# Synchronisation of the modulation accumulator: zero fill, ring loads, accumulating steps and the final reduction

A Trainium2 kernel in raw Bass, reviewed for correctness before it was run.

## The reference

~~~python
import math
import jax, jax.numpy as jnp
from jax import lax
import numpy as np
D_MODEL = 1024
BATCH = 1
SEQ = 256
DEPTH = 2
N_MIXERS = 2
N_META = 16
GDN_HEADS = 8
GDN_HEAD_DIM = 128
GDN_WIDTH = GDN_HEADS * GDN_HEAD_DIM
GDN_CONV = 4
CHUNK = 64
META_PAD = (-N_META) % CHUNK
SC_WIDTH = D_MODEL
SC_CONV = 3
D_FF = 2816
FFN_CONV = 3
N_LAYERS_A = (DEPTH + 1) // 2
N_LAYERS_B = DEPTH // 2
ALPHA = (2.0 * DEPTH) ** 0.25
BETA_INIT = (8.0 * DEPTH) ** -0.25
LN_EPS = 1e-5
RMS_EPS = 1e-6
L2_EPS = 1e-6
def causal_dwconv(x, w):
    width, ch = w.shape
    return lax.conv_general_dilated(
        x, w[:, None, :].astype(x.dtype), window_strides=(1,), padding=[(width - 1, 0)],
        dimension_numbers=("NWC", "WIO", "NWC"), feature_group_count=ch)
def layer_norm(x, g, b):
    xf = x.astype(jnp.float32)
    mu = jnp.mean(xf, axis=-1, keepdims=True)
    var = jnp.mean(jnp.square(xf - mu), axis=-1, keepdims=True)
    y = (xf - mu) * lax.rsqrt(var + LN_EPS) * g.astype(jnp.float32) + b.astype(jnp.float32)
    return y.astype(x.dtype)
def l2norm(x):
    return x * lax.rsqrt(jnp.sum(x * x, axis=-1, keepdims=True) + L2_EPS)
def chunk_gated_delta_rule(q, k, v, g, beta):
    bsz, t_len, h, dk = q.shape
    n = t_len // CHUNK
    def to_chunks(t):
        return jnp.transpose(t.reshape(bsz, n, CHUNK, h, -1), (0, 3, 1, 2, 4))
    q, k, v = to_chunks(q), to_chunks(k), to_chunks(v)
    g = jnp.transpose(g.reshape(bsz, n, CHUNK, h), (0, 3, 1, 2))
    beta = jnp.transpose(beta.reshape(bsz, n, CHUNK, h), (0, 3, 1, 2))
    g = jnp.cumsum(g, axis=-1)
    causal = jnp.tril(jnp.ones((CHUNK, CHUNK), dtype=bool))
    strict = jnp.tril(jnp.ones((CHUNK, CHUNK), dtype=bool), -1)
    decay = jnp.exp(jnp.where(causal, g[..., :, None] - g[..., None, :], -jnp.inf))
    k_beta = k * beta[..., None]
    v_beta = v * beta[..., None]
    m = jnp.where(strict, jnp.einsum("bhnid,bhnjd->bhnij", k_beta, k) * decay, 0.0)
    a_mat = jnp.eye(CHUNK, dtype=q.dtype) + m
    u = lax.linalg.triangular_solve(a_mat, v_beta, left_side=True, lower=True)
    w = lax.linalg.triangular_solve(a_mat, k_beta * jnp.exp(g)[..., None], left_side=True, lower=True)
    qk = jnp.einsum("bhnid,bhnjd->bhnij", q, k) * decay
    q_g = q * jnp.exp(g)[..., None]
    g_last = g[..., -1]
    k_dec = k * jnp.exp(g_last[..., None] - g)[..., None]
    def step(state, inp):
        qg_i, kd_i, u_i, w_i, qk_i, gl_i = inp
        v_new = u_i - jnp.einsum("bhcd,bhde->bhce", w_i, state)
        o_i = jnp.einsum("bhcd,bhde->bhce", qg_i, state) + jnp.einsum("bhij,bhje->bhie", qk_i, v_new)
        state = state * jnp.exp(gl_i)[..., None, None] + jnp.einsum("bhcd,bhce->bhde", kd_i, v_new)
        return state, o_i
    xs = tuple(jnp.moveaxis(t, 2, 0) for t in (q_g, k_dec, u, w, qk, g_last))
    state0 = jnp.zeros((bsz, h, dk, v.shape[-1]), dtype=q.dtype)
    _, o = lax.scan(step, state0, xs)
    return jnp.transpose(o, (1, 0, 3, 2, 4)).reshape(bsz, t_len, h, -1)
def gated_deltanet(h, w_in, conv_w, a_log, dt_bias, norm_w, w_out):
    bsz, seq_len, _ = h.shape
    proj = h @ w_in
    qkv, z, b_raw, a_raw = jnp.split(
        proj, [3 * GDN_WIDTH, 4 * GDN_WIDTH, 4 * GDN_WIDTH + GDN_HEADS], axis=-1)
    qkv = jax.nn.silu(causal_dwconv(qkv, conv_w))
    q, k, v = [t.reshape(bsz, seq_len, GDN_HEADS, GDN_HEAD_DIM).astype(jnp.float32)
               for t in jnp.split(qkv, 3, axis=-1)]
    q = l2norm(q) * (GDN_HEAD_DIM ** -0.5)
    k = l2norm(k)
    beta = jax.nn.sigmoid(b_raw.astype(jnp.float32))
    g = -jnp.exp(a_log.astype(jnp.float32)) * jax.nn.softplus(
        a_raw.astype(jnp.float32) + dt_bias.astype(jnp.float32))
    pad4 = ((0, 0), (META_PAD, 0), (0, 0), (0, 0))
    pad3 = ((0, 0), (META_PAD, 0), (0, 0))
    o = chunk_gated_delta_rule(jnp.pad(q, pad4), jnp.pad(k, pad4), jnp.pad(v, pad4),
                               jnp.pad(g, pad3), jnp.pad(beta, pad3))[:, META_PAD:]
    o = o * lax.rsqrt(jnp.mean(o * o, axis=-1, keepdims=True) + RMS_EPS) * norm_w.astype(jnp.float32)
    o = o * jax.nn.silu(z.reshape(bsz, seq_len, GDN_HEADS, GDN_HEAD_DIM).astype(jnp.float32))
    return o.reshape(bsz, seq_len, GDN_WIDTH).astype(h.dtype) @ w_out
def short_conv_mixer(h, w_in, conv_w, w_out):
    b_gate, c_gate, xv = jnp.split(h @ w_in, 3, axis=-1)
    u = causal_dwconv(c_gate * xv, conv_w)
    return (b_gate * u) @ w_out
def conv_ffn(h, w_up, conv_w, w_down):
    u, gate = jnp.split(h @ w_up, 2, axis=-1)
    u = causal_dwconv(u, conv_w)
    return (jax.nn.silu(u) * gate) @ w_down
def first_inputs(seed: int = 0) -> dict:
    key = jax.random.key(seed)
    ks = iter(jax.random.split(key, 32))
    f32 = jnp.float32
    def nrm(shape, scale):
        return jax.random.normal(next(ks), shape, f32) * scale
    a_in_cols = 4 * GDN_WIDTH + 2 * GDN_HEADS
    dt = jnp.exp(jax.random.uniform(next(ks), (N_LAYERS_A, GDN_HEADS), f32,
                                    math.log(1e-3), math.log(1e-1)))
    return {
        "x": nrm((BATCH, SEQ, D_MODEL), 1.0),
        "meta": nrm((N_META, D_MODEL), 1.0),
        "a_w_in": nrm((N_LAYERS_A, D_MODEL, a_in_cols), D_MODEL ** -0.5),
        "a_conv": nrm((N_LAYERS_A, GDN_CONV, 3 * GDN_WIDTH), GDN_CONV ** -0.5),
        "a_log": jnp.log(jax.random.uniform(next(ks), (N_LAYERS_A, GDN_HEADS), f32, 1.0, 16.0)),
        "a_dt_bias": dt + jnp.log(-jnp.expm1(-dt)),
        "a_norm": 1.0 + nrm((N_LAYERS_A, GDN_HEAD_DIM), 0.02),
        "a_w_out": nrm((N_LAYERS_A, GDN_WIDTH, D_MODEL), BETA_INIT * GDN_WIDTH ** -0.5),
        "b_w_in": nrm((N_LAYERS_B, D_MODEL, 3 * SC_WIDTH), D_MODEL ** -0.5),
        "b_conv": nrm((N_LAYERS_B, SC_CONV, SC_WIDTH), SC_CONV ** -0.5),
        "b_w_out": nrm((N_LAYERS_B, SC_WIDTH, D_MODEL), BETA_INIT * SC_WIDTH ** -0.5),
        "ln_mix_g": 1.0 + nrm((DEPTH, D_MODEL), 0.02),
        "ln_mix_b": nrm((DEPTH, D_MODEL), 0.02),
        "ffn_w_up": nrm((DEPTH, D_MODEL, 2 * D_FF), D_MODEL ** -0.5),
        "ffn_conv": nrm((DEPTH, FFN_CONV, D_FF), FFN_CONV ** -0.5),
        "ffn_w_down": nrm((DEPTH, D_FF, D_MODEL), BETA_INIT * D_FF ** -0.5),
        "ln_ffn_g": 1.0 + nrm((DEPTH, D_MODEL), 0.02),
        "ln_ffn_b": nrm((DEPTH, D_MODEL), 0.02),
    }
def first_block(x, meta, a_w_in, a_conv, a_log, a_dt_bias, a_norm, a_w_out,
              b_w_in, b_conv, b_w_out, ln_mix_g, ln_mix_b,
              ffn_w_up, ffn_conv, ffn_w_down, ln_ffn_g, ln_ffn_b):
    bsz = x.shape[0]
    h = jnp.concatenate(
        [jnp.broadcast_to(meta.astype(x.dtype)[None], (bsz, N_META, D_MODEL)), x], axis=1)
    for i in range(DEPTH):
        j = i // N_MIXERS
        if i % N_MIXERS == 0:
            mix = gated_deltanet(h, a_w_in[j], a_conv[j], a_log[j], a_dt_bias[j], a_norm[j], a_w_out[j])
        else:
            mix = short_conv_mixer(h, b_w_in[j], b_conv[j], b_w_out[j])
        h = layer_norm(ALPHA * h + mix, ln_mix_g[i], ln_mix_b[i])
        h = layer_norm(ALPHA * h + conv_ffn(h, ffn_w_up[i], ffn_conv[i], ffn_w_down[i]),
                       ln_ffn_g[i], ln_ffn_b[i])
    return h[:, N_META:]
DEPTH_2 = 1
FOURIER_GROUPS = 4
FOURIER_WIDTH = D_MODEL // 2
FOURIER_GROUP_DIM = FOURIER_WIDTH // FOURIER_GROUPS
MLA_HEADS = 8
QK_NOPE_DIM = 64
QK_ROPE_DIM = 32
V_HEAD_DIM = (D_MODEL // 2) // MLA_HEADS
Q_LORA_RANK = 384
KV_LORA_RANK = 256
Q_BLOCK = 128
ROPE_THETA = 10000.0
NORM_EPS = 1e-6
N_ADA = 9
W_IN_COLS = FOURIER_WIDTH + Q_LORA_RANK + KV_LORA_RANK + QK_ROPE_DIM + 2 * D_MODEL
SPLIT_1 = FOURIER_WIDTH
SPLIT_2 = SPLIT_1 + Q_LORA_RANK
SPLIT_3 = SPLIT_2 + KV_LORA_RANK
SPLIT_4 = SPLIT_3 + QK_ROPE_DIM
def rms_norm(x, g):
    x32 = x.astype(jnp.float32)
    y = x32 * lax.rsqrt(jnp.mean(x32 * x32, axis=-1, keepdims=True) + NORM_EPS)
    return (y * g.astype(jnp.float32)).astype(x.dtype)
def modulate(h, shift, scale):
    return h * (1 + scale[:, None, :]) + shift[:, None, :]
def swiglu(h, w_gate, w_up, w_down):
    return (jax.nn.silu(h @ w_gate) * (h @ w_up)) @ w_down
def rope_tables(positions):
    half = QK_ROPE_DIM // 2
    inv_freq = 1.0 / (ROPE_THETA ** (jnp.arange(half, dtype=jnp.float32) * 2.0 / QK_ROPE_DIM))
    ang = positions.astype(jnp.float32)[..., None] * inv_freq
    return jnp.cos(ang), jnp.sin(ang)
def apply_rope(x, cos, sin):
    x32 = x.astype(jnp.float32)
    x1, x2 = jnp.split(x32, 2, axis=-1)
    out = jnp.concatenate([x1 * cos - x2 * sin, x2 * cos + x1 * sin], axis=-1)
    return out.astype(x.dtype)
def fourier_mix(u):
    b, s, _ = u.shape
    ug = u.reshape(b, s, FOURIER_GROUPS, FOURIER_GROUP_DIM).astype(jnp.float32)
    f = jnp.fft.fft2(ug, axes=(1, 3), norm="ortho").real
    return f.reshape(b, s, FOURIER_WIDTH).astype(u.dtype)
def mla_attention(q_lat, kv_lat, k_rope, positions, q_norm, w_q_up, kv_norm, w_kv_up):
    b, s, _ = q_lat.shape
    q = (rms_norm(q_lat, q_norm) @ w_q_up).reshape(b, s, MLA_HEADS, QK_NOPE_DIM + QK_ROPE_DIM)
    kv = (rms_norm(kv_lat, kv_norm) @ w_kv_up).reshape(b, s, MLA_HEADS, QK_NOPE_DIM + V_HEAD_DIM)
    q_nope, q_rot = q[..., :QK_NOPE_DIM], q[..., QK_NOPE_DIM:]
    k_nope, v = kv[..., :QK_NOPE_DIM], kv[..., QK_NOPE_DIM:]
    cos, sin = rope_tables(positions)
    q_rot = apply_rope(q_rot, cos[:, :, None, :], sin[:, :, None, :])
    k_rot = apply_rope(k_rope, cos, sin)
    sm_scale = (QK_NOPE_DIM + QK_ROPE_DIM) ** -0.5
    q_nope = q_nope * sm_scale
    q_rot = q_rot * sm_scale
    n_blk = s // Q_BLOCK
    qn_b = q_nope.reshape(b, n_blk, Q_BLOCK, MLA_HEADS, QK_NOPE_DIM).transpose(1, 0, 2, 3, 4)
    qr_b = q_rot.reshape(b, n_blk, Q_BLOCK, MLA_HEADS, QK_ROPE_DIM).transpose(1, 0, 2, 3, 4)
    def attend(blk):
        qn_i, qr_i = blk
        scores = (jnp.einsum('bqhd,bkhd->bhqk', qn_i, k_nope)
                  + jnp.einsum('bqhr,bkr->bhqk', qr_i, k_rot))
        p = jax.nn.softmax(scores.astype(jnp.float32), axis=-1).astype(v.dtype)
        return jnp.einsum('bhqk,bkhd->bqhd', p, v)
    o = lax.map(attend, (qn_b, qr_b))
    return o.transpose(1, 0, 2, 3, 4).reshape(b, s, MLA_HEADS * V_HEAD_DIM)
def second_inputs(seed: int = 0) -> dict:
    key = jax.random.key(seed)
    ks = jax.random.split(key, 24)
    f32 = jnp.float32
    def w(k, shape, fan_in, gain=1.0):
        return (jax.random.normal(k, shape, f32) * (gain * fan_in ** -0.5)).astype(f32)
    def gain(k, shape):
        return 1.0 + 0.02 * jax.random.normal(k, shape, f32)
    L, D = DEPTH_2, D_MODEL
    x = jax.random.normal(ks[0], (BATCH, SEQ, D), f32)
    c = jax.random.normal(ks[1], (BATCH, D), f32)
    offs = jax.random.randint(ks[2], (BATCH, 1), 0, 1024, dtype=jnp.int32)
    positions = (offs + jnp.arange(SEQ, dtype=jnp.int32)[None, :]).astype(jnp.int32)
    return {
        "x": x,
        "c": c,
        "positions": positions,
        "ada_w": w(ks[3], (L, D, N_ADA * D), D, 0.2),
        "ada_b": 0.02 * jax.random.normal(ks[4], (L, N_ADA * D), f32),
        "ffn1_norm": gain(ks[5], (L, D)),
        "ffn1_w_gate": w(ks[6], (L, D, D_FF), D),
        "ffn1_w_up": w(ks[7], (L, D, D_FF), D),
        "ffn1_w_down": w(ks[8], (L, D_FF, D), D_FF),
        "mix_norm": gain(ks[9], (L, D)),
        "w_in": w(ks[10], (L, D, W_IN_COLS), D),
        "q_norm": gain(ks[11], (L, Q_LORA_RANK)),
        "w_q_up": w(ks[12], (L, Q_LORA_RANK, MLA_HEADS * (QK_NOPE_DIM + QK_ROPE_DIM)), Q_LORA_RANK),
        "kv_norm": gain(ks[13], (L, KV_LORA_RANK)),
        "w_kv_up": w(ks[14], (L, KV_LORA_RANK, MLA_HEADS * (QK_NOPE_DIM + V_HEAD_DIM)), KV_LORA_RANK),
        "w_fourier_out": w(ks[15], (L, FOURIER_WIDTH, D), FOURIER_WIDTH),
        "w_mla_out": w(ks[16], (L, MLA_HEADS * V_HEAD_DIM, D), MLA_HEADS * V_HEAD_DIM),
        "w_out": w(ks[17], (L, D, D), D),
        "ffn2_norm": gain(ks[18], (L, D)),
        "ffn2_w_gate": w(ks[19], (L, D, D_FF), D),
        "ffn2_w_up": w(ks[20], (L, D, D_FF), D),
        "ffn2_w_down": w(ks[21], (L, D_FF, D), D_FF),
        "final_norm": gain(ks[22], (D,)),
    }
def second_block(x, c, positions, ada_w, ada_b, ffn1_norm, ffn1_w_gate, ffn1_w_up, ffn1_w_down,
              mix_norm, w_in, q_norm, w_q_up, kv_norm, w_kv_up, w_fourier_out, w_mla_out, w_out,
              ffn2_norm, ffn2_w_gate, ffn2_w_up, ffn2_w_down, final_norm):
    c_act = jax.nn.silu(c)
    for l in range(DEPTH_2):
        mod = c_act @ ada_w[l] + ada_b[l]
        (sh1, sc1, g1, sh2, sc2, g2, sh3, sc3, g3) = jnp.split(mod, N_ADA, axis=-1)
        h = modulate(rms_norm(x, ffn1_norm[l]), sh1, sc1)
        x = x + 0.5 * g1[:, None, :] * swiglu(h, ffn1_w_gate[l], ffn1_w_up[l], ffn1_w_down[l])
        h = modulate(rms_norm(x, mix_norm[l]), sh2, sc2)
        z = h @ w_in[l]
        u_f, q_lat, kv_lat, k_rope, gate_logits = jnp.split(
            z, [SPLIT_1, SPLIT_2, SPLIT_3, SPLIT_4], axis=-1)
        y_a = fourier_mix(u_f) @ w_fourier_out[l]
        y_b = mla_attention(q_lat, kv_lat, k_rope, positions, q_norm[l], w_q_up[l],
                            kv_norm[l], w_kv_up[l]) @ w_mla_out[l]
        gate_a, gate_b = jnp.split(jax.nn.sigmoid(gate_logits), 2, axis=-1)
        y = (gate_a * y_a + gate_b * y_b) @ w_out[l]
        x = x + g2[:, None, :] * y
        h = modulate(rms_norm(x, ffn2_norm[l]), sh3, sc3)
        x = x + 0.5 * g3[:, None, :] * swiglu(h, ffn2_w_gate[l], ffn2_w_up[l], ffn2_w_down[l])
    return rms_norm(x, final_norm)
def setup_inputs(seed=0):
    out = dict(first_inputs(seed))
    for name, value in second_inputs(seed + 1).items():
        if name != "x":
            out[name + "_2"] = value
    return out
def reference(
    x, meta, a_w_in, a_conv, a_log, a_dt_bias, a_norm, a_w_out, b_w_in, b_conv, b_w_out,
    ln_mix_g, ln_mix_b, ffn_w_up, ffn_conv, ffn_w_down, ln_ffn_g, ln_ffn_b, c_2, positions_2,
    ada_w_2, ada_b_2, ffn1_norm_2, ffn1_w_gate_2, ffn1_w_up_2, ffn1_w_down_2, mix_norm_2,
    w_in_2, q_norm_2, w_q_up_2, kv_norm_2, w_kv_up_2, w_fourier_out_2, w_mla_out_2, w_out_2,
    ffn2_norm_2, ffn2_w_gate_2, ffn2_w_up_2, ffn2_w_down_2, final_norm_2,
):
    x = first_block(
        x, meta, a_w_in, a_conv, a_log, a_dt_bias, a_norm, a_w_out, b_w_in, b_conv, b_w_out,
        ln_mix_g, ln_mix_b, ffn_w_up, ffn_conv, ffn_w_down, ln_ffn_g, ln_ffn_b,
    )
    return second_block(
        x, c_2, positions_2, ada_w_2, ada_b_2, ffn1_norm_2, ffn1_w_gate_2, ffn1_w_up_2,
        ffn1_w_down_2, mix_norm_2, w_in_2, q_norm_2, w_q_up_2, kv_norm_2, w_kv_up_2,
        w_fourier_out_2, w_mla_out_2, w_out_2, ffn2_norm_2, ffn2_w_gate_2, ffn2_w_up_2,
        ffn2_w_down_2, final_norm_2,
    )
_drawn_inputs = setup_inputs
def setup_inputs(seed=0):
    import zlib
    import numpy as np
    out = dict(_drawn_inputs(seed))
    spreads = {}
    factors = {'a_norm': 8.0,
     'ada_b_2': 4.644,
     'ffn1_norm_2': 8.0,
     'mix_norm_2': 8.0,
     'q_norm_2': 8.0,
     'w_q_up_2': 8.0,
     'kv_norm_2': 8.0,
     'w_kv_up_2': 4.573,
     'w_mla_out_2': 4.599,
     'ffn2_norm_2': 64.0,
     'final_norm_2': 8.847}
    for name, (base, spread) in spreads.items():
        noise = np.random.default_rng([zlib.crc32(name.encode()), seed]).standard_normal(out[name].shape)
        drawn = base * np.exp(spread * noise) if base else spread * noise
        out[name] = __import__('jax').numpy.asarray(drawn.astype(out[name].dtype))
    for name, factor in factors.items():
        out[name] = (out[name] * factor).astype(out[name].dtype)
    return out
~~~

## The kernel before

This version passed the check below.

Parts that the change does not touch are left out, as marked.

~~~python
from contextlib import ExitStack
import numpy as np
import concourse.bass as bass
from concourse import mybir
F32 = mybir.dt.float32
F32R = mybir.dt.float32r
I32 = mybir.dt.int32
ALU = mybir.AluOpType
ACT = mybir.ActivationFunctionType
AX = mybir.AxisListType
P = 128
D = 1024
KT = D // P
SEQ = 256
META = 16
TOK = SEQ + META
D_FF = 2816
FT = D_FF // P
HEADS = 8
NBLK = 2 * HEADS + 1
MB = NBLK - 1
GROUPS = [(0, 4), (4, 4), (8, 4), (12, 4), (16, 1)]
ALPHA = (2.0 * 2) ** 0.25
LN_EPS, RMS_EPS, L2_EPS, NORM_EPS = 1e-5, 1e-6, 1e-6, 1e-6
SM_SCALE = 96 ** -0.5
PI_IN = float(np.nextafter(np.float32(np.pi), np.float32(0)))
TWO_PI = (6.28125, 0.0019350051879882812, 3.019916050e-7)
LEVELS = 7
N_A = 262
N_F0 = 260
N_B = 258
N_F1 = 256
SLOTS = 4
SLOT_BLOCKS = FT // 2
AHEAD = SLOTS
# ... lines 36 to 49 left out
PHASES = plan()
PH = {p.name: p for p in PHASES}
UNITS = PHASES[-1].first + PHASES[-1].units
BLOCKS_AFTER = {p.name: q.blocks for p, q in zip(PHASES, PHASES[1:])}
ADA_OPS = 9 * KT
ADA_AT = {"up0": 0, "down0": FT, "b_cx": FT + 16, "b_gate": FT + 24, "up1": FT + 28}
CONV_AT = {"up0": 0, "b_cx": FT, "up1": FT + KT}
GATE_AT = {"up0": 0, "up1": FT, "up2": 2 * FT, "up3": 3 * FT}
HID_AT = {"up0": 0, "b_gate": FT, "up1": FT + KT, "up2": 2 * FT + KT, "up3": 3 * FT + KT}
RHS_AT = {"x": 0, "gdn": 8, "ln0": 16, "ln1": 24, "ln2": 32, "rms0": 40, "rms1": 48, "rms2": 56}
C_IDENT, C_MEAN, C_ONES, C_CAUSAL, C_CAUSAL_META, C_SAME_META, C_LEVEL = range(7)
N_CONST = C_LEVEL + LEVELS
# ... lines 62 to 66 left out
V_ACONV = _place(24 * 4)
V_FCONV = _place(2 * FT * 3)
V_BCONV = _place(KT * 3)
V_LN = _place(8 * KT)
V_ANORM = _place(1)
V_ALOG = _place(NBLK)
V_DT = _place(NBLK)
V_HEAD = _place(HEADS)
V_C = _place(KT)
V_ADAB = _place(9 * KT)
V_NORM = _place(4 * KT)
V_QN = _place(3)
V_KVN = _place(2)
V_INVF = _place(1)
V_SIGN = _place(1)
N_VEC = _at
def build(nc, io):
    ctx = ExitStack()
    with ctx:
        sem = lambda name: ctx.enter_context(nc.semaphore(name))
# ... lines 87 to 90 left out
        def new(name, shape, dt=F32):
            size = int(np.prod(shape[1:])) * 4
            spot[0] += (size + 31) // 32 * 32
            return at(name, shape, dt, spot[0] - (size + 31) // 32 * 32)
# ... lines 95 to 107 left out
        alo = new("alo", [P, FT, N_F0], F32R)
        acc = new("acc", [P, 9, D])
        ring_at = spot[0]
        ring = new("ring", [P, 2, D])
# ... lines 112 to 126 left out
        ex = new("ex", [P, NBLK, P])
        ca = new("ca", [P, NBLK, P])
        gu = new("gu", [P, NBLK, P])
        st = new("st", [P, HEADS, P])
        assert spot[0] <= ring_at
        ktm = at("ktm", [P, NBLK, P], F32, hhi_at)
        vtm = at("vtm", [P, NBLK, P], F32, hlo_at)
        ot = at("ot", [P, NBLK, P], F32, xb_at)
        rr = at("rr", [P, HEADS, P], F32, ring_at)
        vn = at("vn", [P, HEADS, P], F32, ring_at + HEADS * P * 4)
        wab = at("wab", [P, KT, 2 * HEADS], F32, ring_at)
        xrep = at("xrep", [P, KT, P], F32, ring_at + 1024)
        spot[0] = arena
        krot = new("krot", [P, SEQ])
        lat = new("lat", [P, 5, SEQ])
        uf = new("uf", [P, 4, SEQ])
        dft = new("dft", [P, 5, SEQ])
        gates = new("gates", [P, 16, SEQ])
        lhi = new("lhi", [P, 5, SEQ], F32R)
        llo = new("llo", [P, 5, SEQ], F32R)
        qt = new("qt", [P, HEADS, SEQ])
        kt_ = new("kt", [P, HEADS, SEQ])
        vt = new("vt", [P, 2, 512])
        pf_at = spot[0]
        pf = new("pf", [P, 2, 4, SEQ])
        rot = at("rot", [P, HEADS, SEQ], F32, pf_at)
        lsq = at("lsq", [P, 5, SEQ], F32, spot[0])
        fhi = new("fhi", [P, 4, SEQ], F32R)
        flo = new("flo", [P, 4, SEQ], F32R)
        assert spot[0] <= ring_at, (spot[0], ring_at)
        spot[0] = arena + SEQ * 4
        ohi = new("ohi", [P, 4, SEQ], F32R)
        olo = new("olo", [P, 4, SEQ], F32R)
        pr = at("pr", [P, 2, 2, SEQ], F32, ring_at)
        pt = at("pt", [P, 2, 2, SEQ], F32, ring_at + 4 * SEQ * 4)
        outb = at("outb", [P, KT, SEQ], F32, arena)
        cs = at("cs", [P, 2, SEQ], F32, small_end)
        pos = at("pos", [P, SEQ], I32, small_end)
        ps = [ctx.enter_context(nc.psum_tensor(f"ps{i}", [P, 512], F32)) for i in range(8)]
        raw_loaded = [sem(f"raw_loaded{s}") for s in range(SLOTS)]
        hi_split = sem("hi_split")
        lo_split = sem("lo_split")
        unit_done = sem("unit_done")
        tiles_read = sem("tiles_read")
        ld_x, ld_small, ld_cm, ld_ada = sem("ld_x"), sem("ld_small"), sem("ld_cm"), [sem("ld_ada0"), sem("ld_ada1")]
        ada_done = sem("ada_done")
        acc_zero = sem("acc_zero")
        rhs_hi, rhs_ready = sem("rhs_hi"), sem("rhs_ready")
        a_tap, a_conv = sem("a_tap"), sem("a_conv")
        f_tap, f_conv, f_gate, hid_hi, hid_ready = sem("f_tap"), sem("f_conv"), sem("f_gate"), sem("hid_hi"), sem("hid_ready")
        mean_mm, xc_ready, sq_ready, var_mm, y_ready, hf_ready = (sem(n) for n in ("mean_mm", "xc_ready", "sq_ready", "var_mm", "y_ready", "hf_ready"))
        dve_step, act_step = sem("dve_step"), sem("act_step")
        out_done = sem("out_done")
        ident = cm[:, C_IDENT, :]
        ones = cm[:, C_ONES, :]
        def v1(i):
            return vec[:, i:i + 1] if isinstance(i, int) else vec[:, bass.ds(i, 1)]
        xrep_ready, mm_gate, g_dve, g_act, gl_ready, mm_cum = (sem(n) for n in ("xrep_ready", "mm_gate", "g_dve", "g_act", "gl_ready", "mm_cum"))
        sq_gdn, mm_norm, cols_ready, d_diff, d_exp, m_ready = (sem(n) for n in ("sq_gdn", "mm_norm", "cols_ready", "d_diff", "d_exp", "m_ready"))
        mm_gb, mm_cb, mm_tr, tr_read, mm_x, x_ready, mm_y, tu_ready = (sem(n) for n in ("mm_gb", "mm_cb", "mm_tr", "tr_read", "mm_x", "x_ready", "mm_y", "tu_ready"))
        mm_v0, v0_read, vm_ready, mm_s0, mm_o0, s_ready = (sem(n) for n in ("mm_v0", "v0_read", "vm_ready", "mm_s0", "mm_o0", "s_ready"))
        mm_ks, r_ready, mm_vn, vn_ready, mm_ds, mm_o, o_read, og_ready = (sem(n) for n in ("mm_ks", "r_ready", "mm_vn", "vn_ready", "mm_ds", "mm_o", "o_read", "og_ready"))
        mods_mm, mods_ready, ls_sq, lat_mm, lat_y, lat_f, lat_hi, lat_ready = (sem(n) for n in ("mods_mm", "mods_ready", "ls_sq", "lat_mm", "lat_y", "lat_f", "lat_hi", "lat_ready"))
        four1, pf_ready, four2, f_hi, f_ready = (sem(n) for n in ("four1", "pf_ready", "four2", "f_hi", "f_ready"))
        q_mm, q_read, k_mm, k_read, v_mm, v_read = (sem(n) for n in ("q_mm", "q_read", "k_mm", "k_read", "v_mm", "v_read"))
        rope_ready, s_mm, m_ready2, p_exp, p_ready, t_mm, t_read, o_mm, o_hi, o_ready = (sem(n) for n in ("rope_ready", "s_mm", "m_ready2", "p_exp", "p_ready", "t_mm", "t_read", "o_mm", "o_hi", "o_ready"))
        ld_rope, ld_dft, ang_ready, cs_ready, y_hi, y_lo = (sem(n) for n in ("ld_rope", "ld_dft", "ang_ready", "cs_ready", "y_hi", "y_lo"))
        c_ready, b_tap = sem("c_ready"), sem("b_tap")
        ogb = at("ogb", [P, HEADS, N_A], F32, arena)
        def S_(i):
            return small[:, i * NBLK:(i + 1) * NBLK]
        def split_hi(act, t, s, blocks):
            if not blocks:
                return
            act.wait_ge(raw_loaded[s], t * 16 + 16)
            if not isinstance(t, int) or t:
                act.wait_ge(unit_done, t * SLOTS + (s + 1 - SLOTS))
            nc.scalar.activation(whi[:, s, 0:blocks * P], raw[:, s, 0:blocks * P], ACT.Copy).then_inc(hi_split, 1)
        def split_lo(dve, t, s, blocks):
            if not blocks:
                return
            dve.wait_ge(hi_split, t * SLOTS + (s + 1))
            nc.vector.tensor_tensor(wlo[:, s, 0:blocks * P], raw[:, s, 0:blocks * P],
                                    whi[:, s, 0:blocks * P], ALU.subtract).then_inc(lo_split, 1)
        def steps(eng, phase, body):
            t0, n = phase.first // SLOTS, phase.units // SLOTS
            after = BLOCKS_AFTER.get(phase.name, 0)
            whole = n if after == phase.blocks else n - 1
            with eng.Fori(0, whole) as i:
                body(i + t0, i, phase.blocks)
            if whole < n:
                body(n - 1 + t0, n - 1, after)
        def col(i):
            return vec[:, bass.ds(i, 1)]
        def bcast(row, n):
            return row.unsqueeze(1).to_broadcast([P, n, row.shape[-1]])
        class Steps:
            def __init__(self, eng, s):
                self.eng, self.s, self.n = eng, s, 0
            def __call__(self, instruction):
                instruction.then_inc(self.s, 1)
                self.n += 1
                return self.n
            def after(self, n=None):
                self.eng.wait_ge(self.s, self.n if n is None else n)
        block = ctx.enter_context(nc.Block())
        @block.sync
        def _(sp):
            for k in range(KT):
                sp.dma_start(hf[:, k, :], io["x"][:, k, :]).then_inc(ld_x, 16)
            sp.dma_start(wab[:], io["w_ab"]).then_inc(ld_small, 16)
            sp.dma_start(vec[:], io["vec"]).then_inc(ld_small, 16)
            sp.dma_start(pos[64:96, :], io["pos"]).then_inc(ld_rope, 16)
            def load(p, t, i):
                for s in range(SLOTS):
                    if not isinstance(t, int) or t:
                        sp.wait_ge(lo_split, t * SLOTS + (s + 1 - SLOTS))
                    sp.dma_start(raw[:, s, 0:p.blocks * P], io["w_" + p.name][i * SLOTS + s]).then_inc(raw_loaded[s], 16)
            for p in PHASES:
                t0, n = p.first // SLOTS, p.units // SLOTS
                begin = 0
                if p.first == 0:
                    load(p, 0, 0)
                    sp.dma_start(cm[:], io["cm"]).then_inc(ld_cm, 16)
                    begin = 1
                with sp.Fori(begin, n) as i:
                    load(p, i + t0, i)
            for m in range(KT):
                sp.wait_ge(hf_ready, 7 * KT + m + 1)
                sp.dma_start(io["out"][:, m, :], outb[:, m, :]).then_inc(out_done, 16)
            sp.wait_ge(out_done, 16 * KT)
        @block.gpsimd
        def _(pool):
            pool.wait_ge(tiles_read, 4 + PH["up0"].first)
            nc.gpsimd.memset(acc[:], 0.0).then_inc(acc_zero, 1)
            for o in range(2):
                pool.dma_start(ring[:, o, :], io["ada_w"][o]).then_inc(ld_ada[o], 16)
            with pool.Fori(1, ADA_OPS // 2) as i:
                for o in range(2):
                    pool.wait_ge(ada_done, i * 2 + (o - 1))
                    pool.dma_start(ring[:, o, :], io["ada_w"][i * 2 + o]).then_inc(ld_ada[o], 16)
            pool.wait_ge(tiles_read, SLOTS + PH["mix"].first)
            pool.dma_start(dft[:], io["dft"]).then_inc(ld_dft, 16)
        @block.scalar
        def _(act):
            mine = Steps(act, act_step)
            def rhs_round(version, k, src, n):
                nc.scalar.activation(hhi[:, k, 0:n], src, ACT.Copy).then_inc(rhs_hi, 1)
            act.wait_ge(ld_small, 32)
            for k in range(KT):
                act.wait_ge(ld_x, 16 * KT)
                rhs_round("x", k, hf[:, k, :], TOK)
            for s in range(SLOTS):
                split_hi(act, 0, s, KT)
            act.wait_ge(g_dve, 1)
            nc.scalar.activation(S_(4), S_(3), ACT.Exp, scale=-1.0).then_inc(g_act, 1)
            nc.scalar.activation(S_(5), S_(1), ACT.Exp, scale=-1.0).then_inc(g_act, 1)
            nc.scalar.activation(S_(6), vec[:, V_ALOG:V_ALOG + NBLK], ACT.Exp).then_inc(g_act, 1)
            act.wait_ge(g_act, 1)
            nc.scalar.activation(S_(4), S_(4), ACT.Ln, bias=1.0).then_inc(g_act, 1)
            act.wait_ge(g_dve, 2)
            nc.scalar.activation(S_(9), S_(7), ACT.Exp).then_inc(g_act, 1)
            nc.scalar.activation(S_(10), S_(10), ACT.Exp).then_inc(g_act, 1)
            nc.scalar.activation(S_(11), S_(8), ACT.Exp).then_inc(g_act, 1)
            def a_kvq(t, i, blocks):
                for s in range(SLOTS):
                    u = i * SLOTS + s
                    act.wait_ge(unit_done, u + 1)
                    nc.scalar.activation(tb[:, s % 2, :], ps[s][:, 0:TOK], ACT.Copy,
                                         scale=col(u * 4 + (V_ACONV + 3))).then_inc(a_tap, 1)
                    split_hi(act, t + 1, s, blocks)
                    act.wait_ge(a_conv, u * 3 + 3)
                    nc.scalar.activation(kvq[:, bass.ds(u * 256, 256)], tb[:, s % 2, META:TOK], ACT.Silu)
                    nc.scalar.activation(kvqm[:, bass.ds(u * META, META)], tb[:, s % 2, 0:META],
                                         ACT.Silu).then_inc(tiles_read, 1)
            with act.Fori(0, 6) as i:
                a_kvq(i, i, KT)
            with act.Fori(6, 8) as i:
                for s in range(SLOTS):
                    act.wait_ge(unit_done, i * SLOTS + (s + 1))
                    nc.scalar.activation(zs[:, i * SLOTS + (s - 24), :], ps[s][:, TOK - N_A:TOK], ACT.Silu).then_inc(tiles_read, 1)
                    split_hi(act, i + 1, s, KT)
            nc.scalar.activation(ex[:, 0:MB, :], kvq[:, 0:MB * P].rearrange("p (b t) -> p b t", t=P), ACT.Square)
            nc.scalar.activation(ex[:, MB, :], kvqm[:, 0:P], ACT.Square).then_inc(sq_gdn, 1)
            nc.scalar.activation(ca[:, 0:MB, :], kvq[:, 16 * 256:24 * 256].rearrange("p (b t) -> p b t", t=P), ACT.Square)
            nc.scalar.activation(ca[:, MB, :], kvqm[:, 2 * P:3 * P], ACT.Square).then_inc(sq_gdn, 1)
# ... lines 313 to 350 left out
            def act_hidden(name, n, taps=None):
                def body(t, i, blocks):
                    for p in range(2):
                        s0, s1 = 2 * p, 2 * p + 1
                        j = i * 2 + p
                        act.wait_ge(unit_done, t * SLOTS + (s0 + 1))
                        if taps is not None:
                            c = j + CONV_AT[name]
                            nc.scalar.activation(tb[:, p, 0:n], ps[s0][:, 0:n], ACT.Copy, scale=col(j * 3 + taps)).then_inc(f_tap, 1)
# ... lines 360 to 409 left out
            MIX = PH["mix"]
# ... lines 411 to 509 left out
        def _(dve):
# ... lines 511 to 625 left out
                last = nc.vector.tensor_scalar(rr[:, h, :], ps[0][:, 0:P], vec[:, V_HEAD + h:V_HEAD + h + 1], None, ALU.mult)
            last.then_inc(vm_ready, 1)
            for c in range(2):
                for q in range(2):
                    r = 2 * c + q
                    dve.wait_ge(mm_ks, r + 1)
                    for j in range(4):
                        h = 4 * q + j
                        b = 2 * h + c
                        last = nc.vector.scalar_tensor_tensor(rr[:, h, :], ps[q][:, j * P:(j + 1) * P], S_(16)[:, b:b + 1],
                                                              vtm[:, b, :], ALU.mult, ALU.add)
                    last.then_inc(r_ready, 1)
                if c == 0:
                    for q in range(2):
                        dve.wait_ge(mm_ds, q + 1)
                        dve.wait_ge(mm_o, q + 1)
                        for j in range(4):
                            h = 4 * q + j
                            last = nc.vector.scalar_tensor_tensor(st[:, h, :], st[:, h, :], S_(11)[:, 2 * h:2 * h + 1],
                                                                  ps[4 + q][:, j * P:(j + 1) * P], ALU.mult, ALU.add)
                        last.then_inc(s_ready, 1)
            dve.wait_ge(mm_norm, 2)
            nn = small[:, 320:320 + NBLK]
            step(nc.vector.tensor_scalar(nn, ps[7][:, 0:NBLK], 1.0 / P, RMS_EPS, ALU.mult, ALU.add))
            rsqrt(small[:, 360:360 + NBLK], nn, NBLK, small[:, 400:400 + NBLK])
            step(nc.vector.tensor_scalar(S_(12), small[:, 360:360 + NBLK], 1.0, None, ALU.mult))
            mine(nc.vector.memset(small[:, 319:320], 0.0))
            nc.vector.memset(small[:, 318:319], 0.0).then_inc(cols_ready, 1)
            for g in (4, 0, 1, 2, 3):
                b0, n = GROUPS[g]
                dve.wait_ge(mm_gb, len(GROUPS) + (1 if g == 4 else g + 2))
                step(nc.vector.tensor_tensor(bn[:, b0:b0 + n, :], ot[:, b0:b0 + n, :],
                                             ps[[1, 2, 3, 4, 0][g]][:, 0:n * P].rearrange("p (b t) -> p b t", t=P), ALU.mult))
                if g == 4:
                    step(nc.vector.scalar_tensor_tensor(
                        ogb[:, :, 0:6], bn[:, MB, :].rearrange("p (h t) -> p h t", t=META)[:, :, META - 6:META],
                        col(V_ANORM), zs[:, :, 0:6], ALU.mult, ALU.mult))
                else:
                    for h in (2 * g, 2 * g + 1):
                        nc.vector.scalar_tensor_tensor(
                            ogb[:, h, 6:N_A].rearrange("p (c t) -> p c t", t=P), bn[:, 2 * h:2 * h + 2, :], col(V_ANORM),
                            zs[:, h, 6:N_A].rearrange("p (c t) -> p c t", t=P), ALU.mult, ALU.mult).then_inc(og_ready, 1)
            for h in range(HEADS):
                rhs_rest("gdn", h, ogb[:, h, :], N_A)
            def dve_ada(o, r):
                dve.wait_ge(ld_ada[r], (o // 2) * 16 + 16)
                if not isinstance(o, int) or o:
                    dve.wait_ge(ada_done, o)
                a_ = acc[:, o // KT, :] if isinstance(o, int) else acc[:, bass.ds(o // KT, 1), :].rearrange("p a n -> p (a n)")
                nc.vector.scalar_tensor_tensor(a_, ring[:, r, :], small[:, bass.ds(o + 440, 1)], a_, ALU.mult, ALU.add).then_inc(ada_done, 1)
            def dve_residual(name, n, off):
                phase = PH[name]
                per = 2 if phase.blocks == SLOT_BLOCKS else 1
                def body(t, i, blocks):
                    for s in range(0, SLOTS, per):
                        m = i * (SLOTS // per) + s // per
                        dve.wait_ge(unit_done, t * SLOTS + (s + per))
                        nc.vector.scalar_tensor_tensor(xb[:, m, 0:n], hf[:, m, off:off + n], ALPHA, ps[s][:, 0:n],
                                                       ALU.mult, ALU.add).then_inc(tiles_read, per)
                        for j in range(per):
                            split_lo(dve, t + 1, s + j, blocks)
                        if name in ADA_AT:
                            for j in range(2):
                                dve_ada(i * 4 + (ADA_AT[name] + s + j), j)
                steps(dve, phase, body)
            def dve_hidden(name, n, taps=None):
                def body(t, i, blocks):
                    for p in range(2):
                        s0, s1 = 2 * p, 2 * p + 1
                        j = i * 2 + p
                        if taps is not None:
                            c = j + CONV_AT[name]
                            dve.wait_ge(f_tap, c + 1)
                            nc.vector.scalar_tensor_tensor(tb[:, p, 0:n], ps[s0][:, 1:n + 1], col(j * 3 + (taps + 1)),
                                                           tb[:, p, 0:n], ALU.mult, ALU.add).then_inc(f_conv, 1)
                            dve.wait_ge(f_conv, c * 2 + 1)
                            nc.vector.scalar_tensor_tensor(tb[:, p, 0:n], ps[s0][:, 2:n + 2], col(j * 3 + (taps + 2)),
                                                           tb[:, p, 0:n], ALU.mult, ALU.add).then_inc(f_conv, 1)
                        split_lo(dve, t + 1, s0, blocks)
                        dve.wait_ge(f_gate, j + (GATE_AT[name] + 1))
                        dve.wait_ge(unit_done, t * SLOTS + (s1 + 1))
                        off = 0 if taps is None else 2
                        nc.vector.tensor_tensor(ab[:, p, 0:n], sb[:, p, 0:n], ps[s1][:, off:off + n], ALU.mult).then_inc(tiles_read, 2)
                        split_lo(dve, t + 1, s1, blocks)
                        if name in ADA_AT:
                            dve_ada(i * 2 + (ADA_AT[name] + p), p)
                        dve.wait_ge(hid_hi, j + (HID_AT[name] + 1))
                        nc.vector.tensor_tensor(alo[:, j, 0:n], ab[:, p, 0:n], ahi[:, j, 0:n], ALU.subtract).then_inc(hid_ready, 1)
                steps(dve, PH[name], body)
            def dve_norm(i, n, src, dst, eps, version=None):
                if i < 4:
                    dve.wait_ge(mean_mm, i + 1)
                    for m in range(KT):
                        nc.vector.tensor_tensor(xb[:, m, 0:n], xb[:, m, 0:n], ps[4][:, 0:n], ALU.subtract).then_inc(xc_ready, 1)
                dve.wait_ge(var_mm, i + 1)
                x_, r_, t_ = tb[:, 0, 0:n], ab[:, 0, 0:n], sb[:, 0, 0:n]
                step(nc.vector.tensor_scalar(x_, ps[5][:, 0:n], eps, None, ALU.add))
                rsqrt(r_, x_, n, t_)
                for m in range(KT + 1):
                    if m < KT:
                        nc.vector.tensor_tensor(xb[:, m, 0:n], src[:, m, 0:n], r_, ALU.mult).then_inc(y_ready, 1)
                    if m and version:
                        rhs_rest(version, m - 1, dst[:, m - 1, 0:n], n)
            dve.wait_ge(c_ready, 1)
            step(nc.vector.tensor_copy(small[:, 440:512].rearrange("p (n k) -> p n k", k=KT), bcast(small[:, 300:308], 9)))
            dve_residual("a_out", N_A, TOK - N_A)
            dve_norm(0, N_A, xb, hf, LN_EPS, "ln0")
            dve.wait_ge(acc_zero, 1)
            dve_hidden("up0", N_F0, V_FCONV)
            dve_residual("down0", N_F0, N_A - N_F0)
            dve_norm(1, N_F0, xb, hf, LN_EPS, "ln1")
            def b_cx(t, i, blocks):
                for p in range(2):
                    m = i * 2 + p
                    c = m + CONV_AT["b_cx"]
                    dve.wait_ge(f_tap, c + 1)
                    dve.wait_ge(unit_done, t * SLOTS + (2 * p + 2))
                    nc.vector.tensor_tensor(tb[:, p, 0:N_F0], tb[:, p, 0:N_F0], ps[2 * p + 1][:, 0:N_F0], ALU.mult).then_inc(f_conv, 1)
                    split_lo(dve, t + 1, 2 * p, blocks)
                    dve.wait_ge(f_conv, c * 2 + 1)
                    nc.vector.tensor_scalar(xb[:, m, 0:N_B], tb[:, p, 0:N_B], col(m * 3 + V_BCONV), None, ALU.mult).then_inc(b_tap, 1)
                    dve.wait_ge(b_tap, m + 1)
                    nc.vector.scalar_tensor_tensor(xb[:, m, 0:N_B], tb[:, p, 1:N_B + 1], col(m * 3 + (V_BCONV + 1)),
                                                   xb[:, m, 0:N_B], ALU.mult, ALU.add).then_inc(f_conv, 1)
                    dve.wait_ge(f_conv, c * 2 + 2)
                    nc.vector.scalar_tensor_tensor(xb[:, m, 0:N_B], tb[:, p, 2:N_B + 2], col(m * 3 + (V_BCONV + 2)),
                                                   xb[:, m, 0:N_B], ALU.mult, ALU.add).then_inc(tiles_read, 2)
                    split_lo(dve, t + 1, 2 * p + 1, blocks)
                    dve_ada(i * 2 + (ADA_AT["b_cx"] + p), p)
            def b_gate(t, i, blocks):
                for s in range(SLOTS):
                    m = i * SLOTS + s
                    dve.wait_ge(unit_done, t * SLOTS + (s + 1))
                    nc.vector.tensor_tensor(ab[:, s % 2, 0:N_B], xb[:, m, 0:N_B], ps[s][:, 2:N_F0], ALU.mult).then_inc(tiles_read, 1)
                    split_lo(dve, t + 1, s, blocks)
                    if s % 2:
                        dve_ada(i * 2 + (ADA_AT["b_gate"] + s // 2), s // 2)
                    dve.wait_ge(hid_hi, m + (HID_AT["b_gate"] + 1))
                    nc.vector.tensor_tensor(alo[:, m, 0:N_B], ab[:, s % 2, 0:N_B], ahi[:, m, 0:N_B], ALU.subtract).then_inc(hid_ready, 1)
            steps(dve, PH["b_cx"], b_cx)
            dve.wait_ge(tiles_read, SLOTS + PH["b_gate"].first)
            steps(dve, PH["b_gate"], b_gate)
            dve_residual("b_out", N_B, N_F0 - N_B)
            dve_norm(2, N_B, xb, hf, LN_EPS, "ln2")
            dve_hidden("up1", N_F1, V_FCONV + FT * 3)
            dve_residual("down1", N_F1, N_B - N_F1)
            dve_norm(3, N_F1, xb, hf, LN_EPS)
            MIX = PH["mix"]
            M0 = MIX.first // SLOTS
            def mix_splits(u, k=1):
                for v in range(u, u + k):
                    nxt = v + SLOTS
                    split_lo(dve, M0 + nxt // SLOTS, nxt % SLOTS, KT)
            R = slice(64, 96)
# ... lines 780 to 906 left out
        def _(pe):
            def unit(t, s, blocks, n, rhi, rlo, out=None, first=True, last=True, k0=0, k_wait=None):
# ... lines 909 to 912 left out
                for k in range(blocks):
                    if k_wait is not None:
                        k_wait(k)
                    w = slice(k * P, (k + 1) * P)
# ... lines 917 to 1043 left out
            pe.wait_ge(cols_ready, 2)
            for g in (4, 0, 1, 2, 3):
                spread([1, 2, 3, 4, 0][g], *GROUPS[g], 12).then_inc(mm_gb, 1)
            def down(name, n):
                t0 = PH[name].first // SLOTS
                def wait_for(h0, upto):
                    def k_wait(k):
                        if h0 + k in upto:
                            pe.wait_ge(hid_ready, HID_AT[name.replace("down", "up")] + h0 + k + 1)
                    return k_wait
                with pe.Fori(t0, t0 + PH[name].units // SLOTS) as t:
                    for s in range(SLOTS):
                        h0 = SLOT_BLOCKS * (s % 2)
                        unit(t, s, SLOT_BLOCKS, n, lambda k: ahi[:, k, 0:n], lambda k: alo[:, k, 0:n], out=ps[s - s % 2][:, 0:n],
                             first=s % 2 == 0, last=s % 2 == 1, k0=h0,
                             k_wait=wait_for(h0, range(FT)) if s < 2 else None)
            def pe_norm(i, n, name=None):
                if i < 4:
                    phase = PH[name]
                    per = 2 if phase.blocks == SLOT_BLOCKS else 1
                    for m in range(KT):
                        pe.wait_ge(tiles_read, SLOTS + phase.first + (m + 1) * per)
                        last = nc.tensor.matmul(ps[4][:, 0:n], cm[:, C_MEAN, :], xb[:, m, 0:n], start=m == 0, stop=m == KT - 1)
                    last.then_inc(mean_mm, 1)
                for m in range(KT):
                    pe.wait_ge(sq_ready, i * KT + m + 1)
                    last = nc.tensor.matmul(ps[5][:, 0:n], cm[:, C_MEAN, :], sqb[:, m, 0:n], start=m == 0, stop=m == KT - 1)
                last.then_inc(var_mm, 1)
            stream(PH["a_out"], N_A, "gdn")
            pe_norm(0, N_A, "a_out")
            stream(PH["up0"], N_A, "ln0")
            down("down0", N_F0)
            pe_norm(1, N_F0, "down0")
            stream(PH["b_cx"], N_F0, "ln1")
            stream(PH["b_gate"], N_F0, "ln1")
            t0 = PH["b_out"].first // SLOTS
            with pe.Fori(t0, t0 + 2) as t:
                for s in range(SLOTS):
                    unit(t, s, KT, N_B, lambda k: ahi[:, k, 0:N_B], lambda k: alo[:, k, 0:N_B],
                         k_wait=None if s else lambda k: pe.wait_ge(hid_ready, HID_AT["b_gate"] + k + 1))
            pe_norm(2, N_B, "b_out")
            stream(PH["up1"], N_B, "ln2")
            down("down1", N_F1)
            pe_norm(3, N_F1, "down1")
            MIX = PH["mix"]
            M0 = MIX.first // SLOTS
            pe.wait_ge(ada_done, ADA_OPS)
            for i in range(9):
                for m in range(KT):
                    last = nc.tensor.matmul(ps[6][:, KT * i + m:KT * i + m + 1], acc[:, i, m * P:(m + 1) * P], ones[:, 0:1], start=True, stop=True)
            last.then_inc(mods_mm, 1)
            pe_norm(4, SEQ)
            stream(PH["up2"], SEQ, "rms0")
            down("down2", SEQ)
            pe_norm(5, SEQ)
            def mix_tile(u, version):
                def k_wait(k):
                    if version:
                        pe.wait_ge(rhs_ready, RHS_AT[version] + k + 1)
                    elif k % 2 == 0:
                        pe.wait_ge(y_lo, k // 2 + 1)
                unit(M0 + u // SLOTS, u % SLOTS, KT, SEQ, lambda k: hhi[:, k, 0:SEQ], lambda k: hlo[:, k, 0:SEQ],
                     k_wait=k_wait if u in (0, 40) else None)
            def mix_blocks(u, place, banks_free=None):
                s = u % SLOTS
                pe.wait_ge(lo_split, MIX.first + u + 1)
                if banks_free:
                    banks_free()
                for k in range(KT):
                    out, r_hi, r_lo, m, first, last, done = place(k)
                    w = slice(k * P, k * P + m)
                    nc.tensor.matmul(out, whi[:, s, w], r_hi, start=first, stop=False)
                    nc.tensor.matmul(out, whi[:, s, w], r_lo, start=False, stop=False)
                    ins = nc.tensor.matmul(out, wlo[:, s, w], r_hi, start=False, stop=last)
                    if done is not None and k < KT - 1:
                        ins.then_inc(done, 1)
                ins.then_inc(unit_done, 1)
            for u in range(26):
                if u == 14:
                    for j in range(5):
                        pe.wait_ge(ls_sq, j + 1)
                        at_ = 0 if j < 3 else SEQ
                        last = nc.tensor.matmul(ps[4][:, at_:at_ + SEQ], ones, lsq[:, j, :], start=j in (0, 3), stop=j in (2, 4))
                    last.then_inc(lat_mm, 1)
                mix_tile(u, "rms1")
            pe.wait_ge(ld_dft, 16)
            pe.wait_ge(tiles_read, SLOTS + MIX.first + 10)
            for j in range(4):
                for g in (2 * (j % 2), 2 * (j % 2) + 1):
                    if j == 0 and g == 0:
                        pe.wait_ge(lat_y, 5)
                    last = nc.tensor.matmul(ps[4 + j][:, (g % 2) * SEQ:(g % 2 + 1) * SEQ], uf[:, g, (j // 2) * P:(j // 2 + 1) * P], dft[:, 0, :], start=True, stop=True)
                last.then_inc(four1, 1)
# ... lines 1137 to 1232 left out
def lay_out(a):
# ... lines 1234 to 1249 left out
    for l, n in ((2, "ffn1"), (3, "ffn2")):
        f[f"w_up{l}"] = pairs_of(a[n + "_w_gate_2"][0], a[n + "_w_up_2"][0])
        f[f"w_down{l}"] = halves_of(a[n + "_w_down_2"][0])
    f["ada_w"] = a["ada_w_2"][0].reshape(KT, P, 9, D).transpose(2, 0, 1, 3).reshape(ADA_OPS, P, D)
    vec = np.zeros((P, N_VEC), np.float32)
    conv = a["a_conv"][0]
# ... lines 1256 to 1277 left out
def mixing_layout(a, f):
# ... lines 1279 to 1298 left out
    f["pos"] = np.tile(a["positions_2"].astype(np.int32), (32, 1))
# ... lines 1300 to 1307 left out
    f["vec"][64:96, V_INVF] = np.tile(inv.astype(np.float32), 2)
# ... lines 1309 to 1312 left out
def kernel(**inputs):
# ... lines 1314 to 1317 left out
    io = {n: nc.dram_tensor("in_" + n, v.shape, mybir.dt.from_np(v.dtype), kind="ExternalInput").ap() for n, v in arrays.items()}
    io["out"] = nc.dram_tensor("out", (P, KT, SEQ), F32, kind="ExternalOutput").ap()
# ... lines 1320 to 1324 left out
~~~

## The change

The change drops the separate semaphore `acc_zero` and lets the zero fill of `acc` be the first count on `ada_done`, so that one counter describes the whole history of the accumulator. Each accumulating step on the vector engine then waits for the fill and all earlier steps in a single wait. The ring refills on gpsimd and the reduction on the tensor engine move their thresholds up by one. The vector engine also no longer stops for the fill before the first feed-forward phase, only at its first accumulating step.

~~~diff
--- before.py
+++ after.py
@@ -169,9 +169,8 @@
         unit_done = sem("unit_done")
         tiles_read = sem("tiles_read")
         ld_x, ld_small, ld_cm, ld_ada = sem("ld_x"), sem("ld_small"), sem("ld_cm"), [sem("ld_ada0"), sem("ld_ada1")]
         ada_done = sem("ada_done")
-        acc_zero = sem("acc_zero")
         rhs_hi, rhs_ready = sem("rhs_hi"), sem("rhs_ready")
         a_tap, a_conv = sem("a_tap"), sem("a_conv")
         f_tap, f_conv, f_gate, hid_hi, hid_ready = sem("f_tap"), sem("f_conv"), sem("f_gate"), sem("hid_hi"), sem("hid_ready")
         mean_mm, xc_ready, sq_ready, var_mm, y_ready, hf_ready = (sem(n) for n in ("mean_mm", "xc_ready", "sq_ready", "var_mm", "y_ready", "hf_ready"))
@@ -257,14 +256,14 @@
             sp.wait_ge(out_done, 16 * KT)
         @block.gpsimd
         def _(pool):
             pool.wait_ge(tiles_read, 4 + PH["up0"].first)
-            nc.gpsimd.memset(acc[:], 0.0).then_inc(acc_zero, 1)
+            nc.gpsimd.memset(acc[:], 0.0).then_inc(ada_done, 1)
             for o in range(2):
                 pool.dma_start(ring[:, o, :], io["ada_w"][o]).then_inc(ld_ada[o], 16)
             with pool.Fori(1, ADA_OPS // 2) as i:
                 for o in range(2):
-                    pool.wait_ge(ada_done, i * 2 + (o - 1))
+                    pool.wait_ge(ada_done, i * 2 + o)
                     pool.dma_start(ring[:, o, :], io["ada_w"][i * 2 + o]).then_inc(ld_ada[o], 16)
             pool.wait_ge(tiles_read, SLOTS + PH["mix"].first)
             pool.dma_start(dft[:], io["dft"]).then_inc(ld_dft, 16)
         @block.scalar
@@ -668,10 +667,9 @@
             for h in range(HEADS):
                 rhs_rest("gdn", h, ogb[:, h, :], N_A)
             def dve_ada(o, r):
                 dve.wait_ge(ld_ada[r], (o // 2) * 16 + 16)
-                if not isinstance(o, int) or o:
-                    dve.wait_ge(ada_done, o)
+                dve.wait_ge(ada_done, o + 1)
                 a_ = acc[:, o // KT, :] if isinstance(o, int) else acc[:, bass.ds(o // KT, 1), :].rearrange("p a n -> p (a n)")
                 nc.vector.scalar_tensor_tensor(a_, ring[:, r, :], small[:, bass.ds(o + 440, 1)], a_, ALU.mult, ALU.add).then_inc(ada_done, 1)
             def dve_residual(name, n, off):
                 phase = PH[name]
@@ -729,9 +727,8 @@
             dve.wait_ge(c_ready, 1)
             step(nc.vector.tensor_copy(small[:, 440:512].rearrange("p (n k) -> p n k", k=KT), bcast(small[:, 300:308], 9)))
             dve_residual("a_out", N_A, TOK - N_A)
             dve_norm(0, N_A, xb, hf, LN_EPS, "ln0")
-            dve.wait_ge(acc_zero, 1)
             dve_hidden("up0", N_F0, V_FCONV)
             dve_residual("down0", N_F0, N_A - N_F0)
             dve_norm(1, N_F0, xb, hf, LN_EPS, "ln1")
             def b_cx(t, i, blocks):
@@ -1086,9 +1083,9 @@
             down("down1", N_F1)
             pe_norm(3, N_F1, "down1")
             MIX = PH["mix"]
             M0 = MIX.first // SLOTS
-            pe.wait_ge(ada_done, ADA_OPS)
+            pe.wait_ge(ada_done, ADA_OPS + 1)
             for i in range(9):
                 for m in range(KT):
                     last = nc.tensor.matmul(ps[6][:, KT * i + m:KT * i + m + 1], acc[:, i, m * P:(m + 1) * P], ones[:, 0:1], start=True, stop=True)
             last.then_inc(mods_mm, 1)
~~~

## The check

The check is the build for the chip, then a run in the instruction-level simulator with its race detector on. The run must end, and the outputs must be finite and agree with the reference within bounds. The ways it can end:

A. it passes
B. a data race: two accesses to the same memory (SBUF, PSUM or DRAM) that nothing orders, a PSUM bank conflict among them
C. a semaphore race: a wait that different increments can meet, or an increment or clear that is not ordered with a wait and can change what the wait sees
D. deadlock or hang: instructions wait on each other for ever, whether the build finds the cycle, the simulator stops, or the run times out
E. NaN or inf turns up in an output or on the way
F. wrong values: finite, but they differ from the reference by more than the check allows
G. a read of memory that was never written or still holds another tile's data, or an access out of bounds
H. the build refuses the kernel: no space, an operand or instruction that the hardware rules do not allow, or a check of the builder such as low-precision accumulation
I. the chip stops the program with an error

## The review, before the run

The new numbering of `ada_done` carries the risk. The memset contributes 1, and step `o` of `dve_ada` raises the value from `o + 1` to `o + 2`.

**Number of steps.** `ADA_OPS` is 72.
- `up0` runs `FT` = 22 hidden tiles, one step each: 0 to 21.
- `down0` has 16 units, so four trips of four steps: 22 to 37.
- `b_cx` has 8 tiles, one step each: 38 to 45.
- `b_gate` has two trips with two steps each: 46 to 49.
- `up1` runs 22 steps: 50 to 71.

The offsets in `ADA_AT` (0, 22, 38, 46, 50) match. The final value is 1 + 72 = 73, which is what `pe.wait_ge(ada_done, ADA_OPS + 1)` asks for. It is reachable and not early.

**Fill against first step.** The Fori trip gives `o = 0` as an expression, and the wait is now unconditional: `dve.wait_ge(ada_done, o + 1)`, that is 1. Only the memset can supply that count, because the vector engine's first increment comes after this wait. The fill is therefore ordered before the first read of `acc`. Waiting on `ld_ada[0]` alone would not have been enough, since the DMA is issued after the memset without waiting for it.

**Step against step.** Eight steps accumulate into the same row, a same-engine read after write. Step `o` waits for `o + 1`, which is the fill plus steps 0 to `o - 1`. The previous write is therefore complete, as before.

**Ring reuse.** The refill for step `2i + o` overwrites what step `2i + o - 2` read. That step leaves the counter at `2i + o`, and the line is `pool.wait_ge(ada_done, i * 2 + o)`. The first case is `i = 1, o = 0`: it waits for 2, the fill plus step 0. The last case is `i = 35, o = 1`: it waits for 71, the fill plus steps 0 to 69. Neither is early and neither is out of reach.

**Two engines on one semaphore.** This place deserves the least trust, since gpsimd and the vector engine both increment `ada_done`. If the two increments were unordered, a threshold could be met by the wrong one. They are ordered: vector step 0 has waited for the value 1, so its increment follows the fill's, and later steps form a chain. Every value from 1 to 73 has exactly one increment that can produce it. `tiles_read` is already incremented by both the scalar and vector engines in the passing version, so shared counters as such are accepted.

**What the removed wait also ordered.** Before the first `dve_ada`, the first `up0` body now writes `tb`, `wlo` and `ab` while the fill may still run. All three stay in use beside `acc` in the same loops, so they cannot share its bytes. The `alo` write comes after `dve_ada` in program order. The old tenants of `acc`'s bytes are protected by the unchanged `pool.wait_ge(tiles_read, 4 + PH["up0"].first)`. Later tenants in the arena follow the tensor engine's read of `acc`, whose wait for 73 still covers the fill.

**Deadlock.** The fill depends on `tiles_read` counts from `a_out`, which the vector engine has issued before it reaches `up0`. The ring loads 0 and 1 need no `ada_done`. After that, steps and refills alternate with two slots of slack. No cycle appears.

**Other uses.** `acc_zero` has no remaining use in the visible code: the declaration, the increment and the wait are all gone. Every visible wait on `ada_done` was moved by one. A wait in the omitted lines would be the only escape, and nothing visible suggests one.

**Numerics, shapes and build rules.** The arithmetic, operands and shapes are unchanged, and `o + 1` is the same kind of register expression as `c * 2 + 1` used elsewhere. There is one semaphore fewer.

Chances: A 94%, B 2%, C 2%, D 1%, E 0%, F 0%, G 0%, H 1%, I 0%.

Forecast: A

## The result

The version passed the check.

## Which parts matter

Each of these was run through the same check:

- the change without its part at lines 266 to 266 (from `pool.wait_ge(ada_done, i * 2 + (o - 1))`) of the kernel before: failed with a data race ("RaceCondition: Single-core race (core 0) / WRITE(ring_60) without proper synchronization with prior op WRITE(ring_60) that updates ld_ada0 to 16, but this WRITE only waited on ld_ada0 >= 0. Both are SDMA packets (numbered per (queue, engine) ring, over the whole run, in the order their producers registered them): prior is packets on SWDGE queue 0 (qPoolDynamic) engines 0,1,2,3,4,5,6,7,8,9,10,11,12,13,14,15 (#0 on engine 0); current is packets on SWDGE queue 0 (qPoolDynamic) engines 0,1,2,3,4,5,6,7,8,9,10,11,12,13,14,15 (#2 on engine 0): same ring (engine")
- the change without its part at lines 672 to 673 (from `if not isinstance(o, int) or o:`) of the kernel before: failed with a data race ("RaceCondition: Single-core race (core 0) / READ(acc_59) without proper synchronization with prior op WRITE(acc_59) which is Pool instruction #5, but this READ is only synchronized with Pool instructions through #4. / Prior Instruction I-827 :  PL Memset wait:S[tiles_read]>=44 out=[dt.float32@acc_59_set:[[9216, 128], [1, 9216]]] mode=Const constant=0  update:S[ada_done]++1")

## Why

The version passed, and two runs with one part left out show that two of the new numbers are needed. The memset gives `ada_done` its first count. Step `o` of `dve_ada` then raises the value from `o + 1` to `o + 2`.

**First step against the fill.** `dve.wait_ge(ada_done, o + 1)` asks for 1 at step 0. The vector engine's first increment comes after that wait, so only the memset can supply the count. The run that kept the old two lines shows the slip. In the `Fori` loop `o` is an expression, so the old test lets the wait through as a wait for 0, which asks for nothing.

The detector reported a `READ(acc_59)` against the Pool memset that carries `update:S[ada_done]++1`. The step still waited on `ld_ada[r]` in that run. So the load's completion did not order the fill, although the load stands after the memset in gpsimd's code. With `acc_zero` gone, the unconditional `o + 1` is what orders the first step after the fill.

**Ring refills.** The refill for step `2i + o` overwrites the slot read by step `2i + o - 2`, which leaves the counter at `2i + o`. `pool.wait_ge(ada_done, i * 2 + o)` asks for exactly that. At `i = 1, o = 0` it asks for 2, the fill plus step 0. Step 0 had waited for `ld_ada[0]` to reach 16, so the first load had landed too.

With the old `o - 1` the same refill asks for 1, which the fill alone meets. The run with that part left out failed on a `WRITE(ring_60)` against the earlier `WRITE(ring_60)` that takes `ld_ada0` to 16. The message says the later write "only waited on ld_ada0 >= 0". That fits this count: without step 0 in the chain, nothing in it had waited for the first load.

**Step against step.** Eight steps add into one row of `acc`. Step `o` waits for the fill and steps 0 to `o - 1`, so the read-modify-writes form a chain. Two engines increment `ada_done`, but step 0 increments only after it has seen the fill's count, so each value has one possible source. The passing run raised no complaint about this.

**The reduction.** There are 22 + 16 + 8 + 4 + 22 = 72 steps, and the fill makes 73. `pe.wait_ge(ada_done, ADA_OPS + 1)` therefore waits for the last step. Left at `ADA_OPS` it would be met after step 70, and nothing in that wait would cover the last write of `acc`. This was not run.

**The removed early wait.** The vector engine now reaches `up0` without waiting for the fill. Its first `acc` access still waits. The tensors that `up0` writes before that have to lie apart from `acc` or be ordered against the fill in another way. `alo` and `acc` are allocated one after the other by `new`, while other placements are in omitted lines. The pass under the race detector covers this for that run; no run isolates it.

**What is not settled.** Nothing shows whether the earlier start of `up0` saves time. One report is printed for each failing run, so other races in those variants are neither shown nor excluded.

## On a chip

The pass rests on the simulator's ordering and its model of semaphores, and nothing shown reports a run on a chip. The Trainium skill's page on DMA says that only the full count of 16 means a load has landed, and its page on the Vector engine says that the drain between operations does not make a read after a write on that engine safe, and that a semaphore does remove the stale read; the code waits in both places. How the gpsimd-issued loads are timed beside the vector work on hardware is left open.

## The review in hindsight

The forecast was right. The deciding step was to renumber `ada_done` as "step `o` of `dve_ada` raises the value from `o + 1` to `o + 2`" and check every visible wait against it, the refill at its first and last case. The refill at `i = 1, o = 0` was worked out as "it waits for 2, the fill plus step 0", and the run with the old wait failed on two writes of the ring. The remark that waiting on `ld_ada[0]` "would not have been enough" was borne out by the other run.

One check was thinner than it reads. For the removed wait, the review listed `tb`, `wlo`, `ab` and `alo`, which are the vector engine's own writes. Other engines are released earlier as well. `ahi` is read right after the `hid_hi` wait, so its write for the same tile, in the omitted lines, may come before the step's wait for the fill. The review did not raise it, and the pass is what covers it.

## What to carry to other kernels

When an initial fill is folded into an existing counter, every wait on that counter moves by the fill's count, here one: the first step and each later one, the reuse of each ring slot and the final reader. A refill wait left behind can be met by the fill alone, and a first step that waits for 0 is not ordered after the fill by that wait. The completion of a DMA that stands later in the same engine's code, issued with no wait for the fill and no explicit drain before it, does not stand in for a count from the fill itself. Work out the first and last threshold of each loop with numbers.
